# A change to a kernel

A Trainium2 kernel in raw Bass. Each change is traced through the code before it is run; then its result is given, and at the end why.

## The inputs

From the reference program:

~~~python
D_MODEL = 1024
BATCH = 1
SEQ = 256
DEPTH = 2
HEAD_DIM = 64
N_SB_HEADS = 8
N_MOBA_HEADS = 8
N_ATT_HEADS = N_SB_HEADS + N_MOBA_HEADS
ATT_W = N_ATT_HEADS * HEAD_DIM
SB_QBLOCK = 128
MOBA_BLOCK = 256
MOBA_TOPK = 3
MOBA_QBLOCK = 32
N_RET_HEADS = 4
RET_DK = D_MODEL // N_RET_HEADS
RET_DV = 2 * RET_DK
RET_QK_W = N_RET_HEADS * RET_DK
RET_V_W = N_RET_HEADS * RET_DV
RET_CHUNK = 128
D_FF = -(-8 * D_MODEL // 768) * 256
ROPE_THETA = 10000.0
NORM_EPS = 1e-6
GN_EPS = 1e-5
NEG = -1e30
N_EVEN = (DEPTH + 1) // 2
N_ODD = DEPTH // 2
CONV_WIDTH = 512
CONV_GROUPS = 8
CONV_K = 3
MLA_HEADS = 8
MLA_Q_LORA = 256
MLA_KV_LORA = 128
MLA_NOPE = 64
MLA_ROPE = 32
MLA_V = 64
MLA_QK = MLA_NOPE + MLA_ROPE
DIL_PATTERNS = ((128, 1), (512, 4), (2048, 16))
DIL_GROUPS = len(DIL_PATTERNS)
DIL_HEADS = 8
DIL_HEAD_DIM = 64
DIL_WIDTH = DIL_HEADS * DIL_HEAD_DIM
N_BRANCH = 3
Q_BLOCK = 128
EPS = 1e-6
SPLIT_POINTS = tuple(int(v) for v in np.cumsum(SPLIT_SIZES)[:-1])
def setup_inputs(seed=0):
    out = dict(first_inputs(seed))
    for name, value in second_inputs(seed + 1).items():
        if name != "x":
            out[name + "_2"] = value
    return out
def setup_inputs(seed=0):
    import zlib
    import numpy as np
    out = dict(_drawn_inputs(seed))
    spreads = {}
    factors = {'norm_g_2': 2.719,
     'b_gate_2': 2.784,
     'conv_b_2': 6.39,
     'q_a_norm_g_2': 8.0,
     'kv_a_norm_g_2': 8.0,
     'mla_q_norm_g_2': 8.0,
     'mla_k_norm_g_2': 8.0,
     'dil_q_norm_g_2': 8.0,
     'dil_k_norm_g_2': 8.0}
    for name, (base, spread) in spreads.items():
        noise = np.random.default_rng([zlib.crc32(name.encode()), seed]).standard_normal(out[name].shape)
        drawn = base * np.exp(spread * noise) if base else spread * noise
        out[name] = jnp.asarray(drawn.astype(out[name].dtype))
    for name, factor in factors.items():
        out[name] = (out[name] * factor).astype(out[name].dtype)
    return out
~~~

## The kernel

This version passes the check below. Parts that the changes do not touch are left out, as marked.

~~~python
from contextlib import ExitStack
import numpy as np
import concourse.bass as bass
from concourse import mybir
D = 1024
T = 256
P = 128
KT = D // P
HD = 64
D_FF = 2816
FT = D_FF // P
EPS = 1e-6
# ... lines 13 to 26 left out
ROTARY = [B_HYB + l * HYB_BLOCKS + 2 for l in range(LAYERS2)]
# ... lines 28 to 32 left out
G_RET_O = G_RET + 48
G_FFN1 = G_RET_O + 8
G_DOWN1 = G_FFN1 + 2 * FT
G_HYB = G_DOWN1 + 8
HYB_TILES = 88 + 24 + 8
G_END = G_HYB + LAYERS2 * HYB_TILES
assert B_HYB % 4 == 0 and HYB_BLOCKS % 4 == 0 and G_HYB % 4 == 0 and HYB_TILES % 4 == 0
C_G0 = 0
C_FINAL = C_G0 + 32
C_RETGN = C_FINAL + 8
C_ADAB = C_RETGN + 16
C_HYB = C_ADAB + 96
L_NORM = 0
L_BGATE = 8
L_CONVW = L_BGATE + 24
L_CONVB = L_CONVW + 12
L_QA = L_CONVB + 4
L_KVA = L_QA + 2
L_DQ = L_KVA + 1
L_DK = L_DQ + 3
LC = L_DK + 3
N_COLS = C_HYB + LAYERS2 * LC
H_BZ, H_DQ, H_DV, H_CZ, H_A = 4, 8, 32, 44, 48
H_MERGE = 64
H_WO = 100
DIL = (1, 4, 16)
# ... lines 59 to 65 stand in the diff
L1_S = len(ATT_S)
L1_T = 8 + 4
L1_O = 8
BESIDE = [[] for _ in range(18)]
for _n in range(H_MERGE - H_CZ):
    BESIDE[0 if _n < 3 else _n - 2 if _n < 12 else _n - 3].append(H_CZ + _n)
TAKEN = [BESIDE[0][:1], BESIDE[0][1:]] + BESIDE[1:17]
TAKEN[9:11] = [TAKEN[9] + TAKEN[10][:1], TAKEN[10][1:]]
ADA_SLOTS = 5
ADA_LATER = 80
RET_PARTS = {}
for _n in range(4):
    for _part, _b in enumerate((31, 32, 33, 35)):
        RET_PARTS.setdefault(_b + 4 * _n, []).insert(0 if _part == 0 else 1, (_n, _part))
ATT_DOTS = sorted([b for b in range(1, 25) if b not in (5, 8, 9, 10, 11, 23)] + [22])
FFN0_DOTS = {}
for _f in range(FT):
    FFN0_DOTS[_f] = [24 + _f + _f // 2] + ([25 + _f + _f // 2] if _f % 2 else [])
DOWN0_DOTS = {b: [57 + n] for n, b in enumerate((0, 1, 2, 4, 6, 8, 10, 12, 14, 16, 18))}
RET_DOTS = [17, 21, 25, 29]
FFN1_DOTS = {_f: [68 + _f] for _f in range(4, 12)}
U_LOW = 320
U_WIDE = T + 2
WEIGHT_TILES = ((256, 640), (0, 384, 128, 512))
PLACES = [((slice(0, T), slice(0, T)), (slice(T, 2 * T), slice(384, 640))),
          ((slice(0, P), slice(T, 384)), (slice(P, T), slice(640, 768)))]
# ... lines 92 to 122 left out
def build(nc, a, out):
# ... lines 124 to 130 left out
    with ctx:
        def sb(name, shape, dt=fp32, stack=ctx):
            return stack.enter_context(nc.sbuf_tensor(name, shape, dt))
        def sem(name):
            return ctx.enter_context(nc.semaphore(name))
        x = sb("x", [P, KT, T])
        sq = sb("sq", [P, KT, T])
# ... lines 138 to 155 left out
        G = ctx.enter_context(nc.psum_tensor("G", [P, 2, 512], fp32))
        S = ctx.enter_context(nc.psum_tensor("S", [P, 3, 512], fp32))
        Tp = ctx.enter_context(nc.psum_tensor("Tp", [P, 2, 512], fp32))
        O = ctx.enter_context(nc.psum_tensor("O", [P, 512], fp32))
# ... lines 160 to 210 left out
        bones = sb("bones", [P, P], stack=second)
        lcs = sb("lcs", [P, 2, 2, 16], stack=second)
        rows = sb("rows", [P, LAYERS2, 2, 96], stack=second)
        dqk = sb("dqk", [P, 24, T], stack=second)
# ... lines 215 to 220 left out
        bias = sb("bias", [P, 768], stack=second)
# ... lines 222 to 229 left out
        at = sb("at", [P, 4, T], stack=second)
# ... lines 231 to 284 left out
        t_done, t_free = sem("t_done"), sem("t_free")
# ... lines 286 to 307 left out
        d_sq, d_rs, d_norm = sem("d_sq"), sem("d_rs"), sem("d_norm")
# ... lines 309 to 314 left out
        y_hi, y_lo = sem("y_hi"), sem("y_lo")
        half_done = sem("half_done")
        m_ready, m_hi, m_lo = sem("m_ready"), sem("m_hi"), sem("m_lo")
        lcol_ready = sem("lcol_ready")
        gain0_ready = sem("gain0_ready")
        u_hi, u_lo = sem("u_hi"), sem("u_lo")
        gain_ready = sem("gain_ready")
        shift_hi, shift_lo = sem("shift_hi"), sem("shift_lo")
        un_hi, un_lo = sem("un_hi"), sem("un_lo")
        q_scaled, q_shifted = sem("q_scaled"), sem("q_shifted")
        gate_scaled, gate_silu, up_done = sem("gate_scaled"), sem("gate_silu"), sem("up_done")
        sqf_ready, sqf_summed = sem("sqf_ready"), sem("sqf_summed")
        ra_ready, mf_ready, mf_root = sem("ra_ready"), sem("mf_ready"), sem("mf_root")
        cs_scaled, csq_ready, z_ready = sem("cs_scaled"), sem("csq_ready"), sem("z_ready")
        dve_own, act_own, pool_own = sem("dve_own"), sem("act_own"), sem("pool_own")
        stored = sem("stored")
        def gslot(g):
            return G[:, g % 2, 0:T]
        def entry_gain(l, k):
            c = C_HYB + LC + L_NORM + k
            return cols[:, c:c + 1] if l else gain0[:, k:k + 1]
        def thin(ap):
            return ap.rearrange("p (k c) -> p k c", c=32)
        def thin_raw(s):
            return raw[:, s, :].rearrange("p (k c) -> p k c", c=P)[:, :, 0:32]
        def first_tile(b):
            return gslot(b) if b < 2 else S[:, b - 2, 0:T]
        def att_out(p):
            return O[:, 0:T] if p < 5 else S[:, p - 5, 0:T]
        def taken(g, r4=0):
            return g // 4 + 1 + r4
        block = ctx.enter_context(nc.Block())
        @block.sync
        def _(sp_):
            sp_.dma_start(silc[:, 0:8], a["c"]).then_inc(in_c, 16)
            sp_.dma_start(cs[0:1, :], a["crow"]).then_inc(in_c, 16)
            sp_.dma_start(ones[:, :], a["ones"]).then_inc(in_ones, 16)
            sp_.dma_start(x[:, :, :], a["x"]).then_inc(in_x, 16)
            sp_.dma_start(cols[:, :], a["cols"]).then_inc(in_cols, 16)
            for q in range(8):
                if q == 4:
                    for n in range(4):
                        sp_.dma_start(raw[:, n, :], a["w"][n]).then_inc(w_raw[n], 16)
                sp_.dma_start(adaw[:, 2 * q:2 * q + 2, :], a["ada"][2 * q:2 * q + 2].rearrange("r p c -> p r c"))\
                   .then_inc(ada_first[q], 16)
            for dst, name in ((usum, "usum"), (sbm, "sbm"), (mcos, "mcos"), (msin, "msin")):
                sp_.dma_start(dst[:, :], a[name]).then_inc(in_att, 16)
            for dst, name in ((ident, "ident"), (cmask, "cmask"), (slopes, "slopes")):
                sp_.dma_start(dst[:, :], a[name]).then_inc(in_const, 16)
            with sp_.Fori(1, N_BLOCKS // 4) as t:
                for s in range(4):
                    sp_.wait_ge(w_lo, t * 4 - 3 + s)
                    sp_.dma_start(raw[:, s, :], a["w"][t * 4 + s]).then_inc(w_raw[s], 16)
            for m in range(1, KT, 2):
                for g in (G_END - KT + m - 1, G_END - KT + m):
                    sp_.wait_ge(slot_free[g % 4], taken(g))
                sp_.dma_start(out[:, m - 1:m + 1, :], x[:, m - 1:m + 1, :]).then_inc(stored, 16)
            sp_.wait_ge(stored, 16 * KT // 2)
        @block.gpsimd
        def _(pool):
# ... lines 375 to 380 left out
            pool.dma_start(bones[:, :], a["bones"]).then_inc(in_hyb, 16)
# ... lines 382 to 385 left out
            for l in range(LAYERS2):
# ... lines 387 to 394 left out
                for head in range(8):
                    taken_s = L1_S + l * HYB_S + (score_uses(7 + head) if head else 1)
                    pool.wait_ge(s_free, taken_s - 1)
                    pool.tensor_tensor(bias[:, 0:512], dist[:, 0:512], slopes[:, head:head + 1].broadcast_to([P, 512]),
# ... lines 399 to 401 left out
                    far, near = (t[:, 512:768].rearrange("p (q c i) -> p q c i", q=2, c=2) for t in (bias, dist))
# ... lines 403 to 408 left out
        def _(pe):
# ... lines 410 to 460 left out
            def run_tokens(b, g, j, b4=0, g4=0, crossed=False):
                for jj, tt in {0: ((0, 0), (0, 1)), 1: ((1, 0), (1, 1)), 2: ((2, 0),), 3: ((3, 0), (2, 1), (3, 1))}[j]:
# ... lines 463 to 469 left out
                    for kk in range(2):
                        k = 2 * jj + kk
                        hh, hl = h[:, k, tt * P:(tt + 1) * P], h[:, k, T + tt * P:T + (tt + 1) * P]
                        if crossed:
# ... lines 474 to 504 left out
            def run_unnormed(b, g, n, src):
# ... lines 506 to 527 left out
                for e in (2, 3):
                    to = G[:, (g + e) % 2, 0:U_WIDE]
                    pe.wait_ge(slot_free[(g + e - 2) % 4], taken(g + e - 2))
                    pe.wait_ge(w_lo, b + e + 1)
                    for k in range(KT):
                        wh, wl = (w[:, (b + e) % 4, k * P:(k + 1) * P] for w in (whi, wlo))
                        pe.matmul(to, wh, src[:, k, 0:U_WIDE], start=(k == 0), stop=False)
                        pe.matmul(to, wh, src[:, k, U_LOW:U_LOW + U_WIDE], start=False, stop=False)
                        ins = pe.matmul(to, wl, src[:, k, 0:U_WIDE], start=False, stop=(k == KT - 1))
# ... lines 537 to 566 left out
            def settle():
                for o in (0, P):
                    pe.matmul(Tp[:, 0, o:o + P], h[:, 0, 0:P].bitcast(fp32), x[:, 0, o:o + P], start=True, stop=True)
            def ada_rows(half, vec, parts=range(2)):
                if half:
                    pe.wait_ge(rows_copied, vec + 1)
                for kk in parts:
                    q = 4 * half + 2 * vec + kk
                    pe.wait_ge(ada_first[q], 16)
                    for j in range(4):
                        ins = pe.matmul(Tp[32 * j:32 * j + 32, vec, :], silcb[:, 4 * kk + j, :],
# ... lines 578 to 581 left out
            def ada_cols(half, vec):
# ... lines 583 to 587 left out
                to = S[:, 2, :] if vec else O
                for m in range(4):
                    ins = pe.matmul(to[:, m:m + 1], adrow[:, vec, m * P:(m + 1) * P], ones[:, 0:1], start=True, stop=True)
# ... lines 591 to 599 left out
            def use_t():
                slot, freed, _ = t_ring.next()
                if not (isinstance(freed, int) and freed == 0):
                    pe.wait_ge(t_free, freed)
                return slot
            def pv_head(odd, parts, ready, bank=None):
                to = O if bank is None else bank
# ... lines 607 to 612 left out
                for n, (v0, v1, p_) in enumerate(parts):
                    pe.matmul(to[o:o + 64, 0:T], v0, p_[:, 0:T], start=(n == 0), stop=False)
                    ins = pe.matmul(to[o:o + 64, P:T], v1, p_[:, T:384], start=False,
# ... lines 616 to 618 left out
            def transposes_p(src):
                slot = use_t()
                for j in range(3):
                    ins = pe.transpose(Tp[:, slot, j * P:(j + 1) * P], src[:, j * P:(j + 1) * P], ident[:, :])
                ins.then_inc(t_done, 1)
# ... lines 624 to 687 left out
            for b in range(24):
# ... lines 689 to 706 left out
                if 1 <= i <= 8:
                    j, col = i - 1, 512 + 64 * (i - 1)
                    pv_head(j % 2, [(vtok[:, 0, col:col + 64], vtok[:, 1, col:col + 64], pt[:, j % 2, :])],
                            (t_free, j + 1))
# ... lines 711 to 755 left out
            def in_halves(to, w, moving, start):
                for o in (0, P):
                    ins = pe.matmul(to[:, o:o + P], w, moving[:, o:o + P], start=start, stop=True)
                return ins
            def ret_sum(hh):
                slot = use_t()
                pe.wait_ge(r_added, hh + 1)
                if hh == 3:
                    in_halves(Tp[:, slot, 0:T], ones[:, :], sq[:, 4, :], True).then_inc(t_done, 1)
                else:
                    pe.matmul(Tp[:, slot, 0:T], ones[:, :], sq[:, 4, :], start=True, stop=True).then_inc(t_done, 1)
# ... lines 767 to 790 left out
            for l in range(LAYERS2):
                b4, g4 = l * (HYB_BLOCKS // 4), l * (HYB_TILES // 4)
                s_ring = Ring(3, L1_S + l * HYB_S)
                t_ring = Ring(2, L1_T + l * HYB_T)
                o_ring = Ring(1, L1_O + l * HYB_O)
                t_base = L1_T + l * HYB_T
# ... lines 797 to 800 left out
                def use_t():
                    slot, freed, _ = t_ring.next()
                    pe.wait_ge(t_free, freed)
                    return slot
                def to_keys(src, at_cols):
                    slot = use_t()
                    for j, c in enumerate(at_cols):
                        ins = pe.transpose(Tp[:, slot, j * P:(j + 1) * P], src[:, c:c + P], ident[:, :])
                    ins.then_inc(t_done, 1)
# ... lines 810 to 841 left out
                def lora_sums(tiles):
                    pe.wait_ge(csq_ready, l + 1)
                    slot = use_t()
                    for k in tiles:
                        ins = pe.matmul(Tp[:, slot, 0:T], ones[:, :], csq[:, k, :], start=(k == tiles[0]),
                                        stop=(k == tiles[-1]))
                    ins.then_inc(t_done, 1)
                def rotary_key():
                    slot = use_t()
                    for j in range(2):
                        ins = pe.matmul(Tp[:, slot, 32 * j:32 * j + 32], kpT[:, j * P:(j + 1) * P], eye4[:, :],
                                        start=True, stop=True)
                    ins.then_inc(t_done, 1)
                def mla_projections():
                    pe.wait_ge(cn_ready, l + 1)
                    pe.wait_ge(in_small, l * 32 + 32)
                    for tt in range(2):
                        for half in range(2):
                            slot = use_s()
                            for k in range(2):
                                ins = pe.matmul(S[:, slot, 0:384], cF[:, k, tt * P:(tt + 1) * P],
                                                wuq[:, k, 384 * half:384 * half + 384], start=(k == 0), stop=(k == 1))
                            ins.then_inc(s_done, 1)
                    for half in range(2):
                        for tt in range(2):
                            slot = use_s()
                            pe.matmul(S[:, slot, :], cF[:, 2, tt * P:(tt + 1) * P], wkv[:, 512 * half:512 * half + 512],
                                      start=True, stop=True).then_inc(s_done, 1)
                def mla_transposes(hh):
                    slot = use_t()
                    pe.wait_ge(qk_ready, l + 1)
                    for n in range(2):
                        for tt in range(2):
# ... lines 875 to 887 stand in the diff
                        run(B_HYB + H_DQ, G_HYB + H_DQ, 1, 8, of_h, b4=b4, g4=g4,
# ... lines 889 to 896 stand in the diff
                        lora_sums((2,))
                    if j == 3:
                        rotary_key()
                    if j == 5:
                        mla_projections()
                    if j >= 19:
                        mla_transposes(j - 19)
                for j in range(12):
                    if j == 8:
                        pe.wait_ge(hy_ready, l + 1)
# ... lines 907 to 913 stand in the diff
                    slot = use_s()
                    q, kk = qkT[:, i, 0:T], qkT[:, i, T:2 * T]
                    pe.matmul(S[:, slot, P:384], q[:, P:T], kk, start=True, stop=True)
                    pe.matmul(S[:, slot, 0:P], q[:, 0:P], kk[:, 0:P], start=True, stop=True).then_inc(s_done, 1)
                def dil_scores(head):
                    p, e = head // 2, head % 2
                    far, near = 64 * e, 64 - 64 * e
                    slots = [use_s(), use_s()]
                    for qt in range(2):
                        for a_ in range(2):
                            q0 = qt * P + 64 * a_
                            ins = pe.matmul(S[64 * a_:64 * a_ + 64, slots[0], PLACES[0][qt][0]],
                                            dqk[far:far + 64, 3 * p + 2 * e, q0:q0 + 64],
                                            dqk[far:far + 64, 12 + 3 * p + 2 * e, 0:T], start=True, stop=True)
                        if qt:
                            ins.then_inc(s_done, 1)
                        for t, swap in ((3 * p + e, 0), (3 * p + 1 + e, 1)):
                            for a_ in range(2):
                                q0, c = qt * P + 64 * a_, qt * P + 64 * (a_ ^ swap)
                                keys = dqk[near:near + 64, 12 + t, q0:q0 + 64]
                                ins = pe.matmul(S[64 * a_:64 * a_ + 64, slots[1], c:c + 64],
                                                dqk[near:near + 64, t, q0:q0 + 64], keys, start=True, stop=True)
                    ins.then_inc(s_done, 1)
                def third_group(i):
                    if i > 8:
                        to_keys(sn[:, (i - 1) % 2, :], WEIGHT_TILES[1])
                def pair_outs(p):
# ... lines 941 to 944 left out
                    pe.wait_ge(t_free, t_base + (HYB_T - 24 + n))
                    for kt in range(2):
                        for e in range(2):
                            i = 2 * p + e
                            to = O[64 * e:64 * e + 64, 0:T]
                            if i < 8:
                                to, v = to[:, P * kt:T], vm[:, kt, 64 * i:64 * i + 64]
# ... lines 952 to 954 left out
                            ins = pe.matmul(to, v, w, start=(kt == 0), stop=(last < 8 and kt == 1))
                    for n in range(4 if last >= 8 else 0):
                        for e in range(2):
                            i = 2 * p + e - 8
                            c = 512 + 512 * (n % 2) + 64 * i
                            ins = pe.matmul(O[64 * e:64 * e + 64, 64 * n:64 * n + 64], dv[:, n // 2, c:c + 64],
                                            pt2[:, e, 64 * n:64 * n + 64], start=False, stop=(n == 3))
                    ins.then_inc(o_done, 1)
                for i in range(17):
                    if i == 0:
# ... lines 965 to 967 left out
                        pe.wait_ge(t_free, t_base + (HYB_T - 24))
                        pe.wait_ge(d_norm, l * 24 + 24)
# ... lines 970 to 1000 left out
        def _(act):
# ... lines 1002 to 1013 left out
            def root(n):
                act.wait_ge(ss_done, n + 1)
                act.activation(rstd[:, :], S[:, 2, 0:T], ACT.Ln, bias=EPS, scale=1.0 / D).then_inc(ln_done, 1)
                act.wait_ge(ln_done, n + 1)
                act.activation(rstd[:, :], rstd[:, :], ACT.Exp, scale=-0.5).then_inc(rstd_ready, 1)
            def norm_hi(base_t, base_h, shift, ks=range(KT)):
                for k in ks:
# ... lines 1021 to 1023 left out
                    else:
                        ins = act.activation(h[:, k, 0:T], sq[:, k, :], ACT.Identity, bias=mod[:, shift + k:shift + k + 1])
                    ins.then_inc(hi_ready, 1)
            t_ring = Ring(2)
            def evac_t(dst, n=384, scale=1.0):
                slot, _, done = t_ring.next()
                act.wait_ge(t_done, done)
                act.activation(dst, Tp[:, slot, 0:n], ACT.Copy, scale=scale).then_inc(t_free, 1)
# ... lines 1032 to 1048 left out
            for half in range(2):
                for vec in range(2):
# ... lines 1051 to 1053 left out
                    act.activation(adrow[:, vec, :], Tp[:, vec, :], ACT.Copy).then_inc(rows_copied, 1)
# ... lines 1055 to 1059 left out
                for k in range(4 * half, 4 * half + 4):
                    act.wait_ge(t_ready, k + 1)
                    act.activation(h[:, k, 0:T], sq[:, k, :], ACT.Identity, bias=mod[:, k:k + 1]).then_inc(hi_ready, 1)
# ... lines 1063 to 1065 left out
            def softplus_part(g2):
# ... lines 1067 to 1070 left out
                chain.link(act.activation(s2, s2, ACT.Exp, scale=-1.0))
                act.activation(s2, s2, ACT.Ln, bias=1.0).then_inc(sb_ln, 1)
            def sb_weights(hh):
                act.wait_ge(s_free, ATT_S.index(f"c{hh}") + 1)
                act.activation(zs[:, hh, :], zs[:, hh, :], ACT.Exp).then_inc(sb_a, 1)
# ... lines 1076 to 1078 left out
            def moba_exps(i):
                act.wait_ge(s_free, ATT_S.index(f"m{i}") + 1)
                for qt, r in ((0, slice(0, P)), (1, slice(P, 384))):
                    ins = act.activation(pr[:, i % 2, r], pr[:, i % 2, r], ACT.Exp, scale=-1.0,
                                         bias=mn[:, i % 2, qt:qt + 1], accum_out=rs[:, i % 2, qt:qt + 1])
                ins.then_inc(p_ready, 1)
            def qkv_tile(b):
# ... lines 1086 to 1095 left out
                if b < 8:
                    dst, scale = mqk[:, b, :], -HD ** -0.5 if b < 4 else 1.0
                else:
                    dst, scale = sqk[:, (b - 12) // 2 + 4 * (b % 2), :], 1.0 if b % 2 else HD ** -0.5
# ... lines 1100 to 1186 left out
            def shift(b):
                act.wait_ge(q_scaled, b + 1)
                act.activation(rqk[:, b, :], rqk[:, b, :], ACT.Identity, bias=scol[:, b:b + 1]).then_inc(q_shifted, 1)
            def ret_part(hh, part):
# ... lines 1191 to 1199 left out
                elif part == 3:
                    slot, _, done = t_ring.next()
                    act.preload_act_table_set(LNEXP)
                    act.wait_ge(t_done, done)
                    act.activation(rstd[:, :], Tp[:, slot, 0:T], ACT.Ln, bias=GN_EPS, scale=1.0 / 512).then_inc(t_free, 1)
                    act.wait_ge(t_free, done)
                    act.activation(rstd[:, :], rstd[:, :], ACT.Exp, scale=-0.5).then_inc(r_norm, 1)
# ... lines 1207 to 1240 left out
            for q in range(2):
                act.wait_ge(gate_scaled, q + 1)
                act.activation(sg[:, q, :], sg[:, q, :], ACT.Silu, bias=scol[:, 2 * q:2 * q + 1]).then_inc(gate_silu, 1)
# ... lines 1244 to 1268 left out
            for l in range(LAYERS2):
                b4, g4 = l * (HYB_BLOCKS // 4), l * (HYB_TILES // 4)
                t_ring = Ring(2, L1_T + l * HYB_T)
                s_base = L1_S + l * HYB_S
                def wait_t():
                    slot, _, done = t_ring.next()
                    act.wait_ge(t_done, done)
# ... lines 1276 to 1298 left out
                if l == 0:
                    chain.link(act.activation(at[:, 2, :], S[:, 2, 0:T], ACT.Ln, bias=EPS, scale=1.0 / D))
                    act.activation(at[:, 3, :], at[:, 2, :], ACT.Exp, scale=-1.0).then_inc(ra_ready, 1)
                    act.activation(ra[:, :], at[:, 2, :], ACT.Exp, scale=-0.5).then_inc(ra_ready, 1)
                    next_hi(2)
                    act.wait_ge(mf_ready, 1)
                    chain.link(act.activation(at[:, 3, :], at[:, 3, :], ACT.Ln, bias=EPS, scale=1.0 / D))
                    act.activation(at[:, 3, :], at[:, 3, :], ACT.Exp, scale=-0.5).then_inc(mf_root, 1)
                else:
                    chain.link(act.activation(rstd[:, :], S[:, 2, 0:T], ACT.Ln, bias=EPS, scale=1.0 / D))
                    act.activation(rstd[:, :], rstd[:, :], ACT.Exp, scale=-0.5).then_inc(rstd_ready, 1)
                    next_hi(2)
                norm_tiles(range(4))
                raw_out(3)
                next_hi(3)
                norm_tiles(range(4, 8))
                for j in range(4, 8):
                    raw_out(j)
                    next_hi(j)
                act.wait_ge(cs_scaled, l + 1)
                for k in range(3):
                    ins = act.activation(csq[:, k, :], cF[:, k, :], ACT.Square)
                ins.then_inc(csq_ready, 1)
                def lora_root(n, width):
                    slot = wait_t()
                    act.activation(cr[:, n, :], Tp[:, slot, 0:T], ACT.Ln, bias=EPS, scale=1.0 / width).then_inc(t_free, 1)
                    act.wait_ge(t_free, L1_T + l * HYB_T + t_ring.n)
                    act.activation(cr[:, n, :], cr[:, n, :], ACT.Exp, scale=-0.5).then_inc(c_ready, 1)
                def rotary_key():
                    slot = wait_t()
                    act.activation(kpe[:, :, :], Tp[:, slot, 0:64].rearrange("p (j c) -> p j c", j=2),
# ... lines 1330 to 1340 stand in the diff
                for j in range(24):
                    done(H_DQ + j)
                    dq = gslot(G_HYB + H_DQ + j)
# ... lines 1344 to 1351 stand in the diff
                        lora_root(1, 128)
                    if j == 3:
                        rotary_key()
                    if j == 6:
                        act.wait_ge(qk_in, l + 1)
                        act.activation(qks[:, :, :, :], qk[:, :, :, :], ACT.Square).then_inc(qk_sq, 1)
                    if j == 9:
                        act.wait_ge(qk_ss, l + 1)
                        chain.link(act.activation(s32[:, :], s32[:, :], ACT.Ln, bias=EPS, scale=1.0 / 96))
                        act.activation(s32[:, :], s32[:, :], ACT.Exp, scale=-0.5).then_inc(qk_rs, 1)
                    if j >= 19:
                        qk_across(j - 19)
                def values_out(grp, tt):
                    g = G_HYB + H_DV + 4 * grp
                    if grp == 0:
                        evac_tokens(g, dv[:, :, 0:512], tt)
                        return
                    for half in range(2):
                        n, r = 2 * half + tt, slice(64 * half, 64 * half + 64)
                        kt, c = (tt, 512 + 512 * half) if grp == 1 else (half ^ tt, 1024 - 512 * half)
                        act.activation(dv[r, kt, c:c + 512], G[r, (g + n) % 2, :], ACT.Copy)\
                           .then_inc(slot_free[(g + n) % 4], 1)
                for j in range(12):
                    if j % 4 == 2:
                        act.wait_ge(tok_done, l * 3 + (6 + j // 4 + 1))
                        values_out(j // 4, 0)
                    done(H_DV + j)
                    if j % 4 == 3:
# ... lines 1380 to 1386 stand in the diff
                    if 1 <= j <= 4:
                        act.wait_ge(z_ready, l * 4 + j)
                        act.activation(sq[:, j - 1, :], bz[:, j - 1, :], ACT.Tanh, scale=0.5).then_inc(tanh_ready, 1)
                def exps(i):
                    s = i % 2
                    if i < 8:
                        act.wait_ge(s_free, s_base + score_uses(i))
                        low = mn2[:, s, :, 0]
                    else:
                        act.wait_ge(mj_ready, l * 8 + (i - 8 + 1))
                        low = mj[:, s, :]
                    for qt, r in enumerate(spans(i)):
                        ins = act.activation(sn[:, s, r], sn[:, s, r], ACT.Exp, scale=-1.0,
                                             bias=low[:, qt:qt + 1], accum_out=rs2[:, s, qt:qt + 1])
                    ins.then_inc(p_ready, 1)
                def y_split(idx, ready, src):
                    act.wait_ge(*ready)
                    act.activation(yh[:, idx, 0:T], src, ACT.Copy).then_inc(y_hi, 1)
                def head_block(j):
                    done(j)
                    t, kind = (j - H_A) // 4, (j - H_A) % 4
                    if j < H_A:
                        act.activation(cz[:, j - H_CZ, :], gslot(G_HYB + j), ACT.Tanh, scale=0.5).then_inc(tanh_ready, 1)
                    elif kind == 0:
                        freed(act.activation(at[:, 0, :], gslot(G_HYB + j), ACT.Copy), j)
                    elif kind == 3:
                        act.activation(at[:, 2, :], gslot(G_HYB + j), ACT.Tanh, scale=0.5).then_inc(tanh_ready, 1)
                    next_hi(j)
                for i in range(18):
# ... lines 1416 to 1423 left out
                    if i >= 1:
                        for j in TAKEN[i]:
                            if j >= H_A and (j - H_A) % 4 == 3:
                                t = (j - H_A) // 4
                                y_split(t, (a_ready, l * 4 + t + 1), at[:, 3, :])
# ... lines 1429 to 1431 left out
                    if 1 <= i <= 16:
                        for c0, c1 in ((0, 384),) if i <= 8 else ((0, 256), (256, 768)):
                            slot = wait_t()
                            act.activation(pt2[:, (i - 1) % 2, c0:c1], Tp[:, slot, 0:c1 - c0], ACT.Copy).then_inc(t_free, 1)
                for mm in range(4):
                    for q in range(9):
                        j = H_MERGE + 9 * mm + q
                        done(j)
                        if q % 3 < 2:
# ... lines 1441 to 1443 left out
                            freed(act.activation(th[:, pair, :], gslot(G_HYB + n), ACT.Tanh, scale=0.5,
                                                 bias=hb[:, col:col + 1]), n)
# ... lines 1446 to 1459 left out
                assert t_ring.n == HYB_T
        @block.vector
        def _(dve):
            chain = Chain(dve, dve_own)
            def lo(n, r4=0):
                s = n % 4
                dve.wait_ge(w_hi, n + 1 + 4 * r4)
                if n in ROTARY:
                    c = C_HYB + LC + L_NORM
                    gain = cols[:, c:c + KT] if ROTARY.index(n) else gain0
                    dve.tensor_tensor(thin(wkp[:, :]), thin(wkp[:, :]), gain.unsqueeze(2).broadcast_to([P, KT, 32]), ALU.mult).then_inc(w_lo, 1)
# ... lines 1471 to 1481 left out
            def mod_gain(v, gain):
                dve.wait_ge(ada_done, 8 * v + 8 - 16)
                chain.link(dve.scalar_tensor_tensor(out=modA[:, :], in0=mod[:, 8 * v:8 * v + 8], scalar=1.0,
                                                    in1=cols[:, gain:gain + 8], op0=ALU.add, op1=ALU.mult))
            def norm(n_rstd, base_t, base_h, gain, shift, then_lo=()):
                dve.wait_ge(rstd_ready, n_rstd)
                for k in range(KT):
                    dve.scalar_tensor_tensor(out=sq[:, k, :], in0=x[:, k, :], scalar=gain(k), in1=rstd[:, :],
# ... lines 1490 to 1509 left out
            for half in range(2):
                k0 = 4 * half
                dve.wait_ge(cols_done, 2 * half + 1)
                dve.tensor_tensor(mod[:, 8 + k0:12 + k0], O[:, 0:4], cols[:, C_ADAB + 8 + k0:C_ADAB + 12 + k0], ALU.add)\
# ... lines 1514 to 1559 left out
            def moba_minima(i):
                slot = wait_s()
                if i >= 2:
                    dve.wait_ge(t_done, 0 + i - 1)
# ... lines 1564 to 1827 left out
            for l in range(LAYERS2):
# ... lines 1829 to 1846 left out
                dve.tensor_scalar(nq[:, :], lcol[:, L_DQ:L_DQ + 3], -HD ** -0.5, None, ALU.mult).then_inc(lcol_ready, 1)
# ... lines 1848 to 1857 left out
                if l == 0:
                    dve.wait_ge(ra_ready, 1)
                    dve.tensor_tensor(at[:, 3, :], S[:, 1, 0:T], at[:, 3, :], ALU.mult).then_inc(mf_ready, 1)
# ... lines 1861 to 1863 left out
                    chain.link(dve.tensor_tensor(rstd[:, :], at[:, 3, :], ra[:, :], ALU.mult))
# ... lines 1865 to 1889 left out
                                                       scalar=lcol[:, L_QA + k:L_QA + k + 1],
                                                       in1=cr[:, k // 2, :], op0=ALU.mult, op1=ALU.mult)
                    ins.then_inc(cn_ready, 1)
                def z_scale(n):
                    g = G_HYB + 4 + n
                    dve.wait_ge(slot_free[g % 4], taken(g) + g4)
                    dve.tensor_tensor(bz[:, n, :], bz[:, n, :], rstd[:, :], ALU.mult).then_inc(z_ready, 1)
                def z_gate(n):
                    dve.wait_ge(z_ready, l * 4 + n + 1)
                    dve.wait_ge(tanh_ready, l * 12 + n + 1)
                    dve.scalar_tensor_tensor(out=bz[:, n, :], in0=sq[:, n, :], scalar=1.0, in1=bz[:, n, :],
                                             op0=ALU.add, op1=ALU.mult)
                def x_normed(k):
                    dve.scalar_tensor_tensor(out=x[:, k, :], in0=x[:, k, :], scalar=cols[:, C_FINAL + k:C_FINAL + k + 1],
                                             in1=ra[:, :], op0=ALU.mult, op1=ALU.mult)
                def mla_in():
                    for tt in range(2):
                        for half in range(2):
                            slot = wait_s()
                            dve.tensor_copy(qk[:, 0, tt, 384 * half:384 * half + 384], S[:, slot, 0:384])\
                               .then_inc(s_free, 1)
                    for tt in range(2):
                        slot = wait_s()
                        dve.tensor_copy(qk[:, 1, tt, :].rearrange("p (h c) -> p h c", c=96)[:, :, 0:64],
                                        S[:, slot, :].rearrange("p (h c) -> p h c", c=64)).then_inc(s_free, 1)
# ... lines 1915 to 1921 stand in the diff
                    ins.then_inc(qk_in, 1)
                qk_rows = qk[:, :, :, :].rearrange("p n t (h c) -> p (n t h) c", c=96)
                s_rows = qks[:, :, :, :].rearrange("p n t (h c) -> p (n t h) c", c=96)
                def mla_sums():
                    dve.wait_ge(qk_sq, l + 1)
                    dve.tensor_reduce(out=s32[:, :], in_=s_rows, op=ALU.add, axis=AX).then_inc(qk_ss, 1)
                def mla_scale():
                    dve.wait_ge(qk_rs, l + 1)
                    chain.link(dve.tensor_scalar(s32[:, 0:16], s32[:, 0:16], -96.0 ** -0.5, None, ALU.mult))
                    chain.link(dve.tensor_tensor(qk_rows, qk_rows, s32[:, :].unsqueeze(2).broadcast_to([P, 32, 96]),
                                                 ALU.mult))
                def mla_gain():
                    for n in range(2):
                        v = qk[:, n, :, :].rearrange("p t (h c) -> p (t h) c", c=96)
                        ins = dve.tensor_tensor(v, v, rows[:, l, n, :].unsqueeze(1).broadcast_to([P, 16, 96]), ALU.mult)
                    chain.link(ins)
                def mla_rope(n):
                    v = qk[:, n, :, :].rearrange("p t (h c) -> p t h c", c=96)
                    x1, x2 = v[:, :, :, 64:80], v[:, :, :, 80:96]
                    w = qks[:, n, :, :].rearrange("p t (h c) -> p t h c", c=96)
                    t1, t2 = w[:, :, :, 0:16], w[:, :, :, 16:32]
                    cos = lcs[:, 0, :, :].unsqueeze(2).broadcast_to([P, 2, 8, 16])
                    sin = lcs[:, 1, :, :].unsqueeze(2).broadcast_to([P, 2, 8, 16])
                    dve.tensor_tensor(t1, x1, sin, ALU.mult)
                    chain.link(dve.tensor_tensor(t2, x2, sin, ALU.mult))
                    dve.tensor_tensor(x1, x1, cos, ALU.mult)
                    chain.link(dve.tensor_tensor(x2, x2, cos, ALU.mult))
                    dve.tensor_tensor(x1, x1, t2, ALU.subtract)
                    ins = dve.tensor_tensor(x2, x2, t1, ALU.add)
                    if n:
                        ins.then_inc(qk_ready, 1)
# ... lines 1953 to 1967 stand in the diff
                        mla_in()
                    if j == 8:
                        mla_sums()
                    if j == 11:
                        mla_scale()
                    if j == 12:
                        dve.wait_ge(in_hyb, 64)
                        mla_gain()
                    if j in (14, 16):
                        mla_rope(j // 2 - 7)
# ... lines 1978 to 1985 stand in the diff
                    if l == 0 and j >= 4:
                        x_normed(j - 4)
                def minima(i):
                    s = i % 2
                    for grp in range(2 if i >= 8 else 1):
                        slot = wait_s()
                        if i >= 8:
                            dve.wait_ge(bias_ready, l * 24 + 3 * (i - 8) + (3 if grp else 1))
                            add = bias[:, 512 * grp:]
                        else:
                            add = cmask[:, :]
                        dve.memset(mark[:, s_ring.n - 1:s_ring.n], 0.0)
                        for qt, (r, to) in enumerate(PLACES[grp] if i >= 8 else zip(spans(i), spans(i))):
                            ins = dve.tensor_tensor_reduce(out=sn[:, s, to], in0=S[:, slot, r], in1=add[:, r], scale=1.0,
                                                           scalar=3e38, op0=ALU.add, op1=ALU.min,
                                                           accum_out=mn2[:, s, qt, grp:grp + 1])
                        ins.then_inc(s_free, 1)
                    if i >= 8:
                        dve.wait_ge(s_free, L1_S + l * HYB_S + s_ring.n)
                        dve.tensor_reduce(out=mj[:, s, :], in_=mn2[:, s, :, :], op=ALU.min, axis=AX).then_inc(mj_ready, 1)
                def normalise(i):
                    s = i % 2
                    dve.wait_ge(p_ready, 8 + l * 16 + i + 1)
                    chain.link(dve.reciprocal(rj[:, s, :], rs2[:, s, :]))
                    for qt, r in enumerate(spans(i)):
# ... lines 2011 to 2017 left out
                def head_block(j):
# ... lines 2019 to 2026 left out
                    if kind == 1:
                        done(j)
                        dve.wait_ge(slot_free[(n - 1) % 4], taken(n - 1) + g4)
                        freed(dve.tensor_tensor(by_four(ua[:, 2:2 + T]), in_fours(gslot(n)), in_fours(at[:, 0, :]), ALU.mult), j)
                        dve.wait_ge(slot_free[n % 4], taken(n) + g4)
                        w = [lcol[:, L_CONVW + 4 * tap + t:L_CONVW + 4 * tap + t + 1] for tap in range(3)]
                        chain.link(dve.tensor_scalar(at[:, 1, :], ua[:, 0:T], w[0], lcol[:, L_CONVB + t:L_CONVB + t + 1],
                                                     ALU.mult, ALU.add))
                        for tap in (1, 2):
                            chain.link(dve.scalar_tensor_tensor(out=at[:, 1, :], in0=ua[:, tap:tap + T], scalar=w[tap],
                                                                in1=at[:, 1, :], op0=ALU.mult, op1=ALU.add))
                    if kind == 2:
                        done(j)
                        freed(dve.tensor_tensor(by_four(at[:, 1, :]), in_fours(gslot(n)), by_four(at[:, 1, :]), ALU.mult), j)
                    if kind == 3:
                        dve.wait_ge(tanh_ready, l * 12 + (8 + t + 1))
                        freed(dve.scalar_tensor_tensor(out=at[:, 2, :], in0=at[:, 2, :], scalar=1.0, in1=gslot(n),
                                                       op0=ALU.add, op1=ALU.mult), j)
                        dve.wait_ge(slot_free[n % 4], taken(n) + g4)
                        dve.scalar_tensor_tensor(out=in_fours(at[:, 3, :]), in0=by_four(at[:, 1, :]), scalar=0.5,
                                                 in1=in_fours(at[:, 2, :]), op0=ALU.mult,
                                                 op1=ALU.mult).then_inc(a_ready, 1)
                    next_lo(j)
                def pair_gate(p):
                    z = bz[:, p, :] if p < 4 else cz[:, p - 4, :]
                    dve.wait_ge(o_done, L1_O + l * 8 + p + 1)
                    to, o = hpair[:, :], O[:, 0:T]
                    if p < 4:
                        to, o, z = in_fours(to), by_four(o), by_four(z)
                    dve.scalar_tensor_tensor(out=to, in0=o, scalar=0.5, in1=z, op0=ALU.mult,
                                             op1=ALU.mult).then_inc(o_free, 1)
                for i in range(18):
# ... lines 2059 to 2067 left out
                    if i >= 1:
                        for j in TAKEN[i]:
                            if j >= H_A and (j - H_A) % 4 == 3:
                                y_split((j - H_A) // 4, at[:, 3, :])
# ... lines 2072 to 2118 left out
def tables():
# ... lines 2120 to 2136 left out
    both = [np.where(half, near(rows_[e][:, None] - own[0, e][None, :], DIL[1], N_BACK[1]),
                     near(rows_[e][:, None] - own[1, e][None, :], DIL[2], N_BACK[2])) for e in range(2)]
# ... lines 2139 to 2143 left out
    t["bones"] = np.kron(np.eye(2), np.ones((64, 64))).astype(f)
    def angles(d):
        inv = f(10000.0) ** (-np.arange(0, d, 2, dtype=f) / f(d))
        return (np.arange(T, dtype=f)[:, None] * inv[None, :]).astype(f)
# ... lines 2148 to 2171 left out
def lay_out(i):
# ... lines 2173 to 2187 left out
    by_tile = np.concatenate([512 * g + HD * head + np.arange(HD) for head, g in units])
    for l in range(LAYERS2):
        w = i["w_in_2"][l]
        at = np.cumsum([0] + [512] * 4 + [256, 128, 32, 512] + [1536] * 3 + [512, 3072])
        a_b, a_c, a_x, a_z, c_q, c_kv, k_pe, b_z, dq, dk, dv, c_z, gate = (w[:, p:q] for p, q in zip(at[:-1], at[1:]))
# ... lines 2193 to 2236 left out
~~~

## The check

Each version is built for the chip and then run in the instruction-level simulator with its race detector on. The run must end, and the outputs must be finite and agree with the reference within bounds. A version can fail by a data race, a semaphore race, a deadlock, NaN or inf, wrong values, a read of memory that it has not written, or a refusal by the build. The simulator fills memory that was never written with NaN and refuses most reads of bytes that still belong to an earlier tile.

## Change 1, to the kernel above

~~~diff
--- before.py
+++ after.py
@@ -59,7 +59,7 @@
 N_BACK = (128, 128, 128)
 SLOPES = [2.0 ** (-8.0 * (n + 1) / 24) for n in range(24)]
 HYB_S = 4 + 4 + 8 + 16
-HYB_T = 2 + 1 + 24 + 8 + 8 + 16
+HYB_T = 2 + 1 + 12 + 8 + 8 + 16
 HYB_O = 8
 ATT_S = ["m0", "m1", "m2", "m3", "z0", "z1", "m4", "m5", "z2", "z3", "m6", "m7", "z4", "z5", "z6", "z7",
          "c0", "c1", "c2", "c3", "c4", "c5", "c6", "c7"]
@@ -875,13 +875,16 @@
                             ins = pe.transpose(Tp[0:96, slot, (2 * n + tt) * P:(2 * n + tt + 1) * P],
                                                qk[:, n, tt, 96 * hh:96 * hh + 96], ident[:, :])
                     ins.then_inc(t_done, 1)
-                def d_sums(j, alone=False):
+                def d_sums(j):
                     slot = use_t()
-                    pe.wait_ge(d_sq, l * 24 + j + 1)
-                    if alone:
-                        in_halves(Tp[:, slot, 0:T], bones[:, :], sq[:, j % 8, :], True).then_inc(t_done, 1)
-                    else:
-                        pe.matmul(Tp[:, slot, 0:T], bones[:, :], sq[:, j % 8, :], start=True, stop=True).then_inc(t_done, 1)
+                    pe.wait_ge(d_sq, l * 24 + j + 2)
+                    for o in (0, P):
+                        for n in range(2):
+                            for r in (0, 64):
+                                c = 64 - r if n else r
+                                ins = pe.matmul(Tp[c:c + 64, slot, n * T + o:n * T + o + P], bones[r:r + 64, r:r + 64],
+                                                sq[r:r + 64, (j + n) % 8, o:o + P], start=True, stop=True)
+                    ins.then_inc(t_done, 1)
                 pe.wait_ge(in_hyb, 64)
                 for j in range(24):
                     if j == 0:
@@ -889,8 +892,8 @@
                             each_k=lambda k: pe.wait_ge(h_ready, 32 + l * 8 + k + 1))
                     else:
                         block1(H_DQ + j)
-                    if j >= 1:
-                        d_sums(j - 1, alone=j == 4 or 5 < j < 19)
+                    if j >= 2 and j % 2 == 0:
+                        d_sums(j - 2)
                     if j == 1:
                         lora_sums((0, 1))
                     if j == 2:
@@ -907,7 +910,7 @@
                     run_tokens(B_HYB + H_DV + j // 4 * 4, G_HYB + H_DV + j // 4 * 4, j % 4, b4, g4,
                                crossed=j >= 8)
                     if j == 0:
-                        d_sums(23)
+                        d_sums(22)
                     if j < 3:
                         mla_transposes(5 + j)
                 def mla_scores(i):
@@ -1330,11 +1333,15 @@
                                    ACT.Copy).then_inc(t_free, 1)
                 def d_root(j):
                     slot = wait_t()
-                    if j >= 2:
-                        act.wait_ge(d_norm, l * 24 + j - 1)
-                    act.activation(at[:, j % 2, :], Tp[:, slot, 0:T], ACT.Ln, bias=EPS, scale=1.0 / HD).then_inc(t_free, 1)
+                    c = j % 4
+                    if j >= 4:
+                        act.wait_ge(d_norm, l * 24 + j - 2)
+                    act.activation(at[:, c, :], Tp[:, slot, 0:T], ACT.Ln, bias=EPS, scale=1.0 / HD)
+                    act.activation(at[0:64, c + 1, :], Tp[64:128, slot, T:2 * T], ACT.Ln, bias=EPS, scale=1.0 / HD)
+                    act.activation(at[64:128, c + 1, :], Tp[0:64, slot, T:2 * T], ACT.Ln, bias=EPS,
+                                   scale=1.0 / HD).then_inc(t_free, 1)
                     act.wait_ge(t_free, L1_T + l * HYB_T + t_ring.n)
-                    act.activation(at[:, j % 2, :], at[:, j % 2, :], ACT.Exp, scale=-0.5).then_inc(d_rs, 1)
+                    act.activation(at[:, c:c + 2, :], at[:, c:c + 2, :], ACT.Exp, scale=-0.5).then_inc(d_rs, 1)
                 def qk_across(hh):
                     slot = wait_t()
                     act.activation(qkT[:, hh, :], Tp[0:96, slot, :], ACT.Copy).then_inc(t_free, 1)
@@ -1344,8 +1351,8 @@
                     act.activation(sq[:, j % 8, :], dq, ACT.Square).then_inc(d_sq, 1)
                     freed(act.activation(dqk[:, j, :], dq, ACT.Copy), H_DQ + j)
                     next_hi(H_DQ + j)
-                    if j >= 1:
-                        d_root(j - 1)
+                    if j >= 2 and j % 2 == 0:
+                        d_root(j - 2)
                     if j == 1:
                         lora_root(0, 256)
                     if j == 2:
@@ -1380,7 +1387,7 @@
                         values_out(j // 4, 1)
                     next_hi(H_DV + j)
                     if j == 0:
-                        d_root(23)
+                        d_root(22)
                         act.preload_act_table_set("exp_and_others")
                     if j < 3:
                         qk_across(5 + j)
@@ -1915,7 +1922,7 @@
                     for tt in range(2):
                         slot = wait_s()
                         dve.tensor_copy(vm[:, tt, :], S[:, slot, :]).then_inc(s_free, 1)
-                    dve.wait_ge(t_free, L1_T + l * HYB_T + 6)
+                    dve.wait_ge(t_free, L1_T + l * HYB_T + 4)
                     for tt in range(2):
                         ins = dve.tensor_copy(qk[:, 1, tt, :].rearrange("p (h c) -> p h c", c=96)[:, :, 64:96],
                                               bc(kpe[:, tt, :], 8))
@@ -1953,15 +1960,15 @@
                     else:
                         chain.link(ins)
                 def d_norm_tile(j):
-                    dve.wait_ge(d_rs, l * 24 + j + 1)
+                    dve.wait_ge(d_rs, l * 12 + j // 2 + 1)
                     kind = j % 3
                     gain = nq[:, kind:kind + 1] if j < 12 else lcol[:, L_DK + kind:L_DK + kind + 1]
-                    dve.scalar_tensor_tensor(out=dqk[:, j, :], in0=dqk[:, j, :], scalar=gain, in1=at[:, j % 2, :],
+                    dve.scalar_tensor_tensor(out=dqk[:, j, :], in0=dqk[:, j, :], scalar=gain, in1=at[:, j % 4, :],
                                              op0=ALU.mult, op1=ALU.mult).then_inc(d_norm, 1)
                 for j in range(24):
                     next_lo(H_DQ + j)
-                    if j >= 2:
-                        d_norm_tile(j - 2)
+                    if j >= 3:
+                        d_norm_tile(j - 3)
                     if j == 3:
                         lora_gain()
                     if j == 5:
@@ -1978,8 +1985,8 @@
                     if j >= 20:
                         z_scale(j - 20)
                 for j in range(12):
-                    if j < 2:
-                        d_norm_tile(22 + j)
+                    if j < 3:
+                        d_norm_tile(21 + j)
                     next_lo(H_DV + j)
                     if 3 <= j <= 6:
                         z_gate(j - 3)
~~~

### Trace

1. The diff, hunk by hunk.
 - `HYB_T`: the term 24 becomes 12, so there are 47 T-ring uses per layer instead of 59.
 - PE `d_sums(j)`: handles two tiles per Tp slot with eight 64x64 matmuls. It touches `Tp`, `bones`, `sq`, `d_sq` and `t_done`.
 - PE loop: `d_sums(j - 2)` on even j, then `d_sums(22)` in the value loop.
 - ACT `d_root`: three Ln and one Exp into `at[:, c:c+2]`, with a new `d_norm` wait.
 - ACT loops: `d_root(j - 2)` on even j, then `d_root(22)`.
 - DVE `mla_in`: the `t_free` offset goes from 6 to 4.
 - DVE `d_norm_tile`: waits on `d_rs` at `l * 12 + j // 2 + 1`, reads `at[:, j % 4, :]`, and runs three tiles behind.

2. T-ring count. PE uses per layer: 2 `lora_sums`, 1 rotary, 12 `d_sums` (0, 2, ..., 22), 8 `mla_transposes`, then 8 + 16 weight transposes. The sum is 47, which equals the new constant. `HYB_T - 24` in `pair_outs` counts back over the last 8 + 16 uses, so that 24 is not the altered term. This closes.

3. T-ring order. PE: j=1 lora; j=2 `d_sums(0)`, lora; j=3 rotary; j=4 `d_sums(2)`. ACT: j=1 `lora_root(0)`; j=2 `d_root(0)`, `lora_root(1)`; j=3 rotary; j=4 `d_root(2)`. These agree, and rotary is the fourth use, which the `+ 4` in `mla_in` matches. Late: PE j=20 has `d_sums(18)` then transpose 1, and j=22 has `d_sums(20)` then transpose 3. The value loop at j=0 has `d_sums(22)` then transpose 5. ACT has the same order. This closes.

4. Are both squares ready? `pe.wait_ge(d_sq, l * 24 + j + 2)`: for j=0, 2 squares; for j=10, 12; for j=22, 24. `d_sq` is incremented once per tile, so tiles j and j+1 are there. Reuse of `sq[:, j % 8, :]`: tile 8 overwrites tile 0 at ACT j=8, while `d_root(0)` waited for its matmuls at j=2. Tile 9 overwrites tile 1, read by the same group. The tanh writes to `sq[:, 0..3]` start at value j=1, after `d_root(22)`. This closes.

5. Arithmetic. For n=0 the halves stay in place: r=0 goes to c=0 and r=64 to c=64. For n=1 they cross: rows 0:64 go to `Tp[64:128, slot, T:2T]`, and rows 64:128 to `Tp[0:64, slot, T:2T]`. ACT reads `Tp[64:128, ...]` into `at[0:64, c + 1]` and the reverse, which undoes the crossing. `bones` is `np.kron(np.eye(2), np.ones((64, 64)))`, so both diagonal blocks are ones. The slot holds 2T = 512 fp32, exactly one 2 KiB bank. Each output has `start=True, stop=True` and nothing accumulates later, so clearing has_written bits in the bank loses no sum. Values close.

6. `at` reuse. `d_root(4)` writes slots 0 and 1 and waits `d_norm` 2, so tiles 0 and 1 have been read. `d_root(22)` has c=2 and waits 20, covering tiles 18 and 19. The Exp waits for the increment on the last Ln; ACT is strict FIFO in the Trainium skill's ScalarE queue description. On the DVE side, tile 0 needs `d_rs` 1, tile 1 also 1, tile 13 needs 7, tile 23 needs 12; there are twelve increments per layer. Slots 2 and 3 carry the mean-square values of layer 0 before the loop. ACT passes `act.wait_ge(cs_scaled, l + 1)` before `d_root(2)`; where DVE increments `cs_scaled` is left out, so that edge is not judged.

7. Can the waits close a cycle? DVE j=3 needs `d_root(0)` from ACT j=2. ACT j=6 runs `d_root(4)`, which needs tile 1 from DVE j=4. DVE j=11 runs tile 8, which needs `d_root(8)` from ACT j=10, which needs tile 5 from DVE j=8. In the value loop, DVE j=1 runs tile 22, needing `d_root(22)` at ACT j=0, which needs tile 19 from DVE j=22. Every edge points back. PE's `d_norm` 24 comes from DVE value j=2. This closes.

8. Later owners of `at`: ACT `head_block` writes `at[:, 0, :]` and `at[:, 2, :]` for tiles at H_A and H_A+3. These are n=4 in `BESIDE[2]` and n=7 in `BESIDE[5]`, later than PE's `pe.wait_ge(d_norm, l * 24 + 24)` at i=0. This closes.

9. Operand legality of the 64x64 matmuls. `dil_scores` already uses 64-row operands at 0 or 64 with outputs at 0 or 64, so the tile positions are printed elsewhere. The array position follows the operands' start partitions, as the Trainium skill's TensorE page says.

10. Are the four tiles ordered within their bank? For o=0 the order is (row 0, col 0), (row 64, col 64), (row 0, col 64), (row 64, col 0), all into `Tp[:, slot, ...]`. The second writes partitions 64:128 at columns 0:128; the third writes partitions 64:128 at columns 256:384. They use different row tiles and the same bank and quadrants 2 and 3. The fourth likewise meets the first's quadrants 0 and 1. Nothing stands between them: `use_t` and the `d_sq` wait come before the group, and the sole `t_done` increment follows it.

11. Does queue order close that? The Trainium skill's PSUM page says different row tiles cannot access the same bank at the same time, that software must synchronise them, and that two such writes of one tiling mode into one bank and quadrant raise the collision error (measured at 4 or more columns). Matmuls complete in program order, but on different row groups they overlap with starts about 4 ns apart, while 128 columns take longer. Queue order is therefore not enough. The comparison is `dil_scores`: `slots[0]` receives only `far` rows and `slots[1]` only `near` rows, so each bank there has one row tile. The removed `d_sums` used all 128 rows, one row tile. The suspicion stands in every call.

12. Weighing. Ring counts, semaphore targets, reuse distances and arithmetic close. The one fault is the unsynchronised pair of row tiles in one Tp bank, met first at `d_sums(0)` of layer 0. The data is finite and correct if the writes are taken one at a time, so a checker that treats PE as strictly serial would let it through. The forecast is a PSUM bank conflict reported as a race.

Verdict before the run: it fails with a data race (chance of passing: 36 in 100).

### Result

The version failed with a data race.

~~~text
PsumBankConflict: PSUM bank conflict (core 0): PE WRITE(Tp) and the earlier PE WRITE(Tp) both use PSUM bank 6, partitions 64-95, and nothing orders them: the earlier instruction is PE instruction #5729 and engine PE is only synchronized with PE instructions through #5701. PSUM collision: two Tensor Engine matmuls from different row tiles (stationary operands at SBUF partitions 64 and 0, tiling mode 64x64) write the same PSUM bank quadrant (partitions 64-127 and 64-127) without ordering. The PE array runs different row tiles of one tiling mode concurrently; on trn2 this is NRT error 1004 (PSUM_COLLISION) at 4 or more fp32 columns per matmul and silently wrong sums at 1-2 columns.
Prior Instruction I-5158 :  PE Matmult out=[dt.float32@Tp_set+66048:[[1024, 64], [1, 128]]] in=[dt.float32@sq_set+131072:[[2048, 64], [1, 128]], dt.float32@bones_set+8256:[[128, 64], [1, 64]]] start_tensor_calc=True stop_tensor_calc=True tile_size=(64, 64) tile_position=(64, 64) 
Current Instruction I-5159 :  PE Matmult out=[dt.float32@Tp_set+66304:[[1024, 64], [1, 128]]] in=[dt.float32@sq_set+256:[[2048, 64], [1, 128]], dt.float32@bones_set:[[128, 64], [1, 64]]] start_tensor_calc=True stop_tensor_calc=True tile_size=(64, 64) tile_position=(0, 64) 
~~~

## Trying a fix

Steps 10 and 11 found it: I-5158 (`bones` from partition 64) and I-5159 (from 0) both write bank 6 of `Tp`, unordered. A repair needs one row tile per bank. Full-height `bones` provides it without extra slots or waits, and the ScalarE reads must then uncross.

~~~diff
--- before.py
+++ after.py
@@ -879,10 +879,6 @@
                     slot = use_t()
                     pe.wait_ge(d_sq, l * 24 + j + 2)
-                    for o in (0, P):
-                        for n in range(2):
-                            for r in (0, 64):
-                                c = 64 - r if n else r
-                                ins = pe.matmul(Tp[c:c + 64, slot, n * T + o:n * T + o + P], bones[r:r + 64, r:r + 64],
-                                                sq[r:r + 64, (j + n) % 8, o:o + P], start=True, stop=True)
+                    for n in range(2):
+                        ins = in_halves(Tp[:, slot, n * T:(n + 1) * T], bones[:, :], sq[:, (j + n) % 8, :], True)
                     ins.then_inc(t_done, 1)
                 pe.wait_ge(in_hyb, 64)
@@ -1337,7 +1333,5 @@
                     if j >= 4:
                         act.wait_ge(d_norm, l * 24 + j - 2)
-                    act.activation(at[:, c, :], Tp[:, slot, 0:T], ACT.Ln, bias=EPS, scale=1.0 / HD)
-                    act.activation(at[0:64, c + 1, :], Tp[64:128, slot, T:2 * T], ACT.Ln, bias=EPS, scale=1.0 / HD)
-                    act.activation(at[64:128, c + 1, :], Tp[0:64, slot, T:2 * T], ACT.Ln, bias=EPS,
+                    act.activation(at[:, c:c + 2, :], Tp[:, slot, :].rearrange("p (n c) -> p n c", n=2), ACT.Ln, bias=EPS,
                                    scale=1.0 / HD).then_inc(t_free, 1)
                     act.wait_ge(t_free, L1_T + l * HYB_T + t_ring.n)
~~~

All four matmuls of a group now use the same 128 rows, so no second row tile meets them in the bank. The zero blocks of `bones` keep the two 64-row sums apart, and both tiles come out uncrossed. One Ln fills `at[:, c:c + 2, :]`; 47 ring uses and every semaphore count stay. The remaining risk is a hidden second fault, such as an earlier use of `at` slots 2 and 3 in left-out lines, which the printed waits make unlikely. Chance of passing: 87 in 100.

The patched version passed the check.

The pass confirms that the reported pair is gone and no second fault showed; the patched version was not run on a chip. It cures the fault and keeps two tiles per slot, but gives up the 64x64 row tiles and any overlap between them. "A repair needs one row tile per bank" is too strict: the message's test is per quadrant, so an ordering or separate quadrants would also satisfy it.

## Why change 1 failed

The deciding rule is in the Trainium skill's PSUM page and in the message: unordered writes from different row tiles of one tiling mode into one bank and quadrant collide. At 128 columns a chip would be harmed (error 1004). The removed `d_sums` was protected because its matmuls took all 128 rows of `bones`. The vendor sentence quoted on that page names the bank without quadrants; one row tile in the bank meets that reading too.

The trace in hindsight. The forecast was right. Steps 10 and 11 decided it: step 10 names the exact pair, "(row 64, col 64)" then "(row 0, col 64)", and step 11 ties it to the PSUM rule and shows that queue order does not help. Recounted: 47 ring uses, rotary as the fourth, and `d_norm` 20 for `d_root(22)` all hold. Step 6 left the `cs_scaled` edge open because its increment is left out; the patched version keeps that use of `at` and passes the check, so the check found no fault there.

To carry over. When a full-height matmul is split into smaller row tiles, list for each PSUM bank and quadrant which row tiles write it; two different ones of one tiling mode need an ordering between them or separate banks or quadrants, since queue order is not enough.
